# A change to a kernel

A Trainium2 kernel in raw Bass. Each change is traced through the code before it is run; then its result is given, and at the end why.

## The inputs

From the reference program:

~~~python
D_MODEL = 1024
BATCH = 1
SEQ = 512
DEPTH = 1
CHUNK = 64
POOL_WIDTH = 1024
POOL_WINDOWS = (2, 4, 8, 16)
POOL_GROUPS = len(POOL_WINDOWS)
POOL_GROUP_WIDTH = POOL_WIDTH // POOL_GROUPS
HGRN_WIDTH = 1024
HGRN_EXPAND = 128
HGRN_HEADS = HGRN_WIDTH // HGRN_EXPAND
HGRN_HEAD_V = HGRN_WIDTH // HGRN_HEADS
MIX_WIDTH = POOL_WIDTH + HGRN_WIDTH
IN_WIDTH = 2 * POOL_WIDTH + 4 * HGRN_WIDTH
EPS = 1e-6
N_BRANCH = 4
BRANCH_WIDTH = 512
Q_BLOCK = 128
GM_GROUPS = 4
GM_CHUNK = 128
GM_GROUP_DIM = BRANCH_WIDTH // GM_GROUPS
DSA_HEADS = 4
DSA_HEAD_DIM = BRANCH_WIDTH // DSA_HEADS
DSA_LATENT = 128
IDX_HEADS = 4
IDX_DIM = 64
TOPK_MAX = 256
CONV_WIDTH = 3
FOX_HEADS = 4
FOX_HEAD_DIM = BRANCH_WIDTH // FOX_HEADS
W = BRANCH_WIDTH
IN_SPLITS = (
    W, W, W,
    W, DSA_LATENT, IDX_HEADS * IDX_DIM, IDX_DIM, IDX_HEADS, W,
    W, W, W, W,
    W, W, W, FOX_HEADS, W,
    N_BRANCH * D_MODEL,
)
IN_WIDTH_2 = sum(IN_SPLITS)
_drawn_inputs = setup_inputs
def setup_inputs(seed=0):
    out = dict(first_inputs(seed))
    for name, value in second_inputs(seed + 1).items():
        if name != "x":
            out[name + "_2"] = value
    return out
def setup_inputs(seed=0):
    import zlib
    import numpy as np
    out = dict(_drawn_inputs(seed))
    spreads = {}
    factors = {'ada_b': 4.162,
     'pool_scale': 5.148,
     'hgrn_norm_w': 4.024,
     'norm_post_w': 3.37,
     'gm_ln_g_2': 21.889,
     'gm_ln_b_2': 51.127,
     'gm_b_s_2': 10.353,
     'dsa_kv_g_2': 8.0,
     'fox_b_f_2': 29.96}
    for name, (base, spread) in spreads.items():
        noise = np.random.default_rng([zlib.crc32(name.encode()), seed]).standard_normal(out[name].shape)
        drawn = base * np.exp(spread * noise) if base else spread * noise
        out[name] = __import__('jax').numpy.asarray(drawn.astype(out[name].dtype))
    for name, factor in factors.items():
        out[name] = (out[name] * factor).astype(out[name].dtype)
    return out
~~~

## The kernel

This version passes the check below. Parts that the changes do not touch are left out, as marked.

~~~python
import numpy as np
import concourse.bass as bass
from concourse import mybir
from contextlib import ExitStack
P = 128
S = 512
TT = S // P
D = 1024
KT = D // P
HEADS = 8
C = 64
NC = S // C
# ... lines 13 to 22 left out
for kt in range(1, KT):
    FETCH += [("fk", kt)] + [("ada", j) for j in (2 * kt + 2, 2 * kt + 3) if j < 2 * KT]
# ... lines 25 to 38 left out
for j in range(KT):
# ... lines 40 to 42 left out
FETCH += ORDER[KT:]
UNIT = {u: n for n, u in enumerate(ORDER)}
FIRST_PAIR, LAST_PAIR = 2, 2 * KT - 1
# ... lines 46 to 51 left out
HALF = S // 2
T_STEP = {step: i + 1 for i, step in enumerate([(1, "full"), (2, "full"), (1, "lo"), (2, "lo"), (3, "full"), (4, "full"),
                                               (4, "lo"), (3, "lo")])}
M_SPLIT_AT = {("sa", LAST_PAIR): 0, ("sb", LAST_PAIR): 1, ("sc", LAST_PAIR): 2, ("w2", 0): 3}
def raw_done(u):
    if u[0] == "ga" and u[1] >= 2 * FIRST_PAIR:
        return STEP["sc" if u[1] % 2 else "sd", u[1] // 2]
    return STEP[u]
STEP = {u: k for k, u in enumerate(USED)}
ADA_RING = 8
# ... lines 62 to 68 stand in the diff
def wo_pair(j):
    return j if j < 8 else (j + 4) % 8
def ada_count(kind, j):
    return 16 * (kind == "gate_ada") + j + 1
GATES = ("gp", "gh", "az", "bz", "cz", "dz")
PANELS = ("f", "q", "u", "gp", "gh", "bq", "au", "az", "bz", "cc", "cx", "cb", "cz", "dq", "dk", "dz", "ga")
PAIRS = ("pw", "br")
BY_DVE = ("gp", "gh", "pw", "az", "bz", "cz", "dz", "cx", "cb", "br", "w2")
GATE_ORDER = [u for u in USED if u[0] in GATES]
RESULT = {}
# ... lines 79 to 93 left out
def to_split(k):
    if k < KT - 1:
        return [k + 1]
    return [KT, KT + 1, KT + 2] if k == KT - 1 else [k + AHEAD] if k + AHEAD < len(USED) else []
# ... lines 98 to 151 left out
for _name, _n in (("c", 8), ("ada_b", 16), ("pre_w", 8), ("pool_scale", 8), ("lb", 8), ("nw", 1),
                  ("conv_w", 12)):
    PAR[_name] = slice(_at, _at + _n)
    _at += _n
NPAR = _at
def program(nc, dram, out):
    f32, f32r, bf16, i32 = mybir.dt.float32, mybir.dt.float32r, mybir.dt.bfloat16, mybir.dt.int32
    ALU, ACT, AX = mybir.AluOpType, mybir.ActivationFunctionType, mybir.AxisListType
    with ExitStack() as ctx:
# ... lines 161 to 183 left out
        R_HT = take(32768)
        R_B, R_K, R_Q, R_V, R_MP = (take(16384) for _ in range(5))
# ... lines 186 to 192 left out
        decay = small[:, 72:88].rearrange("p (h c) -> p h c", h=HEADS)
        ss_y, rstd_y = small[:, 88:100], small[:, 100:104]
        _c = [104]
        def cols(n):
# ... lines 197 to 199 left out
        ss_h, rstd_h, ss_kv, rstd_kv, ss_o, rstd_o = (cols(n) for n in (4, 4, 4, 4, 8, 8))
        top_max, top_neg, row_sum, row_inv = cols(32), cols(32), cols(32), cols(32)
        bn, bn_mean, rstd_v, cum_q, idx_w, top8, bf_col, pick_f, forget_tok = (
            cols(n) for n in (24, 8, 4, 16, 16, 8, 1, 8, 16))
# ... lines 204 to 208 left out
        hT_full = at("hT_full", R_Q, [P, KT, S])
        hT_hi = at("hT_hi", R_HT, [P, KT, S], f32r)
        hT_lo = at("hT_lo", R_HT + 16384, [P, KT, S], f32r)
# ... lines 212 to 214 left out
        forget_g = at("forget_g", R_B, [P, HEADS, S])
        attn = [at("attn0", R_ATT, [P, HEADS // 2, S]), at("attn1", R_B, [P, HEADS // 2, S])]
        near = [at("near0", R_V + 13312, [P, HEADS // 2 * TT, B]),
                at("near1", R_H + 8192, [P, HEADS // 2 * TT, B])]
        scaled = at("scaled", R_K, [P, 2, HEADS, S])
# ... lines 220 to 305 left out
        acc = [ctx.enter_context(nc.psum_tensor(f"acc{n}", [P, S], f32)) for n in range(4)]
        side = [ctx.enter_context(nc.psum_tensor(f"side{n}", [P, S], f32)) for n in range(4)]
        def sem(name):
            return ctx.enter_context(nc.semaphore(name))
# ... lines 310 to 314 left out
        hi_made, lo_made = sem("hi_made"), sem("lo_made")
# ... lines 316 to 321 left out
        x_rstd, xT_made, xT_copied = sem("x_rstd"), sem("xT_made"), sem("xT_copied")
        mod_summed, h_full, h_hi, h_lo = sem("mod_summed"), sem("h_full"), sem("h_hi"), sem("h_lo")
        x_squared, x0_made, x7_made = sem("x_squared"), sem("x0_made"), sem("x7_made")
# ... lines 325 to 343 left out
        tiles_made, f_heads_made = sem("tiles_made"), sem("f_heads_made")
# ... lines 345 to 373 left out
        def wait_tile(eng, end, t):
            if t < TT - 1:
                eng.wait_ge(tiles_made, (TT - 1) * GROUP_ENDS.index(end) + t + 1)
            else:
                eng.wait_ge(unit_used, STEP[end] + 1)
        def split_at(k):
            if USED[k] == ("bs", 0):
                return first_hi[:, :], first_lo[:, :]
            return w_hi[:, k % SPLITS, :], w_lo[:, k % SPLITS, :]
# ... lines 383 to 397 left out
        def banks_of(p):
            return side if p % 2 == 0 else acc
# ... lines 400 to 407 left out
        def _(sp):
            for kind, j in FETCH:
# ... lines 410 to 421 left out
                if n >= RING:
# ... lines 423 to 425 left out
                    else:
                        sp.wait_ge(lo_made, raw_done(last) + 1)
# ... lines 428 to 440 left out
        def _(pool):
# ... lines 442 to 463 left out
            pool.wait_ge(h_lo, KT)
# ... lines 465 to 473 left out
            pool.wait_ge(ms_made, HEADS)
# ... lines 475 to 496 left out
            for half in (slice(0, S), slice(S, D)):
# ... lines 498 to 502 left out
        def _(act):
# ... lines 504 to 508 left out
            def split_hi(k):
# ... lines 510 to 521 left out
                nc.scalar.activation(split_at(k)[0][:, 0:WIDTH.get(kind, U)], strip_of(k), ACT.Copy).then_inc(hi_made, 1)
# ... lines 523 to 525 left out
            nc.scalar.activation(tmp8, par[:, PAR["c"]], ACT.Exp, scale=-1.0).then_inc(c_exp, 1)
# ... lines 527 to 529 left out
            def rstd_of_x(t):
                then(nc.scalar.activation(rstd[:, t:t + 1], ss[:, t:t + 1], ACT.Ln, scale=1.0 / D, bias=EPS))
                then(nc.scalar.activation(rstd[:, t:t + 1], rstd[:, t:t + 1], ACT.Exp, scale=-0.5))
                nc.scalar.activation(turn_x[:, t, :], ident[:, :], ACT.Copy, scale=rstd[:, t:t + 1]).then_inc(x_rstd, 1)
            act.wait_ge(consts, 2)
            square_x(0)
            rstd_of_x(0)
            act.wait_ge(x_squared, 1)
            rstd_of_x(1)
            for t in (2, 3):
                square_x(t)
                rstd_of_x(t)
            def copy_xT(kt):
# ... lines 543 to 554 stand in the diff
                nc.scalar.activation(hT_full[:, kt, :], src, ACT.Identity, scale=scale, bias=shift).then_inc(h_full, 1)
            def weigh_strips(kt):
                j = 2 * kt
                act.wait_ge(ada_in[j % ADA_RING], 16 * (j // ADA_RING + 1))
                act.wait_ge(mod_summed, kt - 1)
                for strip in BY_ACT[kt]:
                    nc.scalar.activation(ada_acc[:, kt % 2, strip, :], ada_tile(j)[:, strip * 256:(strip + 1) * 256],
                                         ACT.Copy, scale=silu_c[:, strip:strip + 1]).then_inc(strip_weighed, 1)
            split_hi(0)
            modulate_h(0)
            for kt in XT_COPIES:
# ... lines 566 to 568 left out
            def copy_out(dst, result, by, **more):
                nc.scalar.activation(dst, acc[result % 4][:, :], ACT.Copy, **more).then_inc(by, 1)
            def enter_second_block():
                def square_y(t):
                    wait_tile(act, ("wo", 15), t)
                    nc.scalar.activation(y_squares[:, :], acc[(RESULT["wo", 1] + t) % 4][:, :], ACT.Square,
                                         accum_out=ss_y[:, 4 + t:5 + t]).then_inc(y_squared, 1)
                def rstd_of_y(t):
                    act.wait_ge(y_squared, t + 1)
                    then(nc.scalar.activation(rstd_y[:, t:t + 1], ss_y[:, 4 + t:5 + t], ACT.Ln, scale=1.0 / D,
                                              bias=ss_y[:, 8 + t:9 + t]))
                    nc.scalar.activation(rstd_y[:, t:t + 1], rstd_y[:, t:t + 1], ACT.Exp, scale=-0.5).then_inc(y_rstd, 1)
                def rstd_of_x2(t):
                    act.wait_ge(x2_made, t + 1)
                    then(nc.scalar.activation(x2_squares[:, :], x2[t], ACT.Square, accum_out=ss_h[:, t:t + 1]))
                    then(nc.scalar.activation(rstd_h[:, t:t + 1], ss_h[:, t:t + 1], ACT.Ln, scale=1.0 / D, bias=EPS))
                    nc.scalar.activation(rstd_h[:, t:t + 1], rstd_h[:, t:t + 1], ACT.Exp, scale=-0.5).then_inc(x2_rstd, 1)
                def upper_h2(t):
                    for n in (2 * t, 2 * t + 1):
                        act.wait_ge(x2T_made, n + 1)
                        half = n % 2
                        nc.scalar.activation(hT_hi[:, 4 * half:4 * half + 4, t * P:(t + 1) * P],
                                             side[n % 4][:, :].rearrange("p (k s) -> p k s", s=P), ACT.Copy)\
# ... lines 592 to 612 left out
            def side_slot(slot):
                for s in TURN_AT.get(slot, []):
                    n, w = BANK2.index(("turn", s)), (s // 4 % TT + 1) * P
# ... lines 616 to 618 left out
                    nc.scalar.activation(probsT[:, s % 2, 0:w], side[2][:, 0:w], ACT.Copy).then_inc(bank2_read, 1)
                for s in SUM_AT.get(slot, []):
                    if s % 4 == 3:
                        q = s // 4
                        act.wait_ge(summed, s + 1)
                        if s < SPARSE:
                            if q:
                                act.wait_ge(turned, BANK2.index(("up", q - 1)) + 1)
                            nc.scalar.activation(lat_out[:, :], side[3][:, :], ACT.Copy).then_inc(bank3_read, 1)
                        else:
                            tok = slice((q % TT) * P, (q % TT + 1) * P)
                            nc.scalar.activation(y_raw["d"][:, :, tok], side[3][:, :].rearrange("p (h s) -> p h s", s=P),
                                                 ACT.Copy).then_inc(bank3_read, 1)
                if slot in UP_AT:
                    q = UP_AT[slot]
                    n = BANK2.index(("up", q))
                    act.wait_ge(turned, n + 1)
                    nc.scalar.activation(y_raw["b"][:, :, q * P:(q + 1) * P],
                                         side[2][:, :].rearrange("p (h s) -> p h s", s=P), ACT.Copy).then_inc(bank2_read, 1)
                for s in SCORES_AT.get(slot, []):
                    w = (s // 4 % TT + 1) * P
                    act.wait_ge(max_made, s + 1)
                    if s >= 2:
                        act.wait_ge(turned, BANK2.index(("turn", s - 2)) + 1)
                    nc.scalar.activation(probs[:, s % 2, 0:w], side[s % 2][:, 0:w], ACT.Exp, bias=top_neg[:, s:s + 1],
                                         accum_out=row_sum[:, s:s + 1]).then_inc(exp_made, 1)
            def gate_sigmoid(n):
                act.wait_ge(silu_bound, n + 1)
                then(nc.scalar.activation(gate_e(n), gate_e(n), ACT.Ln))
                nc.scalar.activation(gate_e(n), gate_e(n), ACT.Exp, scale=-1.0).then_inc(silu_sig, 1)
            def upper_parts(kind, j, n):
                done_head = n - 2 if n else -1
                if done_head >= 0:
                    act.wait_ge(o_final, done_head + 1)
                    nc.scalar.activation(mixh_hi[done_head], o_sb[:, :], ACT.Copy).then_inc(mixh_hi_made, 1)
                if kind == "gh":
                    act.wait_ge(kT_made, j + 1)
                    wait_freed(act, RESULT["pw", 3] + 1)
                    nc.scalar.activation(mixp_hi[:, j, :], mix_pool[:, j, :], ACT.Copy).then_inc(mixp_hi_made, 1)
            def rstd_of_head(n):
                act.wait_ge(ms_made, n + 1)
                then(nc.scalar.activation(o_sq[:, :], side[3][:, :], ACT.Ln, scale=1.0 / P, bias=EPS))
                nc.scalar.activation(o_sq[:, :], o_sq[:, :], ACT.Exp, scale=-0.5).then_inc(o_rstd, 1)
            def copy_keys(n):
                act.wait_ge(kT_made, n + 1)
                nc.scalar.activation(k_decT[:, :, :], side[0][:, 0:S - P].rearrange("p (t k) -> p t k", t=TT - 1), ACT.Copy)\
# ... lines 665 to 667 left out
            def spread_near(pair):
# ... lines 669 to 671 left out
                for b in range(P // B):
                    nc.scalar.activation(blocks(attn[pair], b, b), near[pair][b * B:(b + 1) * B, :, :], ACT.Copy)
            def copy_outer(m):
                act.wait_ge(scores_made, m + 1)
                pair, l = m // NL, m % NL
                if l == NS:
                    ps = side[LEVEL_BANKS[m][0] % 4]
                    for b in (0, 2):
                        ins = nc.scalar.activation(blocks(attn[pair], b, b + 1),
                                                   ps[b * B:(b + 1) * B, :].rearrange("p (n s) -> p n s", s=B), ACT.Copy)
                    ins.then_inc(outer_copied, 1)
                else:
                    for i, use in enumerate(LEVEL_BANKS[m]):
                        nc.scalar.activation(
                            attn[pair][0:C, 2 * i:2 * i + 2, :].rearrange("p h (t o s) -> p (h t) o s", o=2, s=C)[:, :, 1, :],
                            side[use % 4][0:C, :].rearrange("p (n s) -> p n s", s=C), ACT.Copy).then_inc(outer_copied, 1)
            gates = 0
            finals = [0]
            before = None
# ... lines 691 to 701 stand in the diff
                if before in GATES and (kind, j) != ("wo", 0):
                    gate_sigmoid(gates - 1)
                before = kind
                g = DIFF_AT.get((kind, j))
                if g is not None:
                    act.wait_ge(d_made, g + 1)
                    if g:
                        act.wait_ge(unit_used, STEP["pw", g - 1] + 1)
                    nc.scalar.activation(d_hi[:, :, :], sums[(g + 1) % 2][:, :, 0:S], ACT.Copy).then_inc(d_hi_made, 1)
                for h in GATES_AT.get((kind, j), []):
                    act.wait_ge(f_bound, h + 1)
                    then(nc.scalar.activation(forget_g[:, h, :], forget_g[:, h, :], ACT.Ln))
                    nc.scalar.activation(forget_g[:, h, :], forget_g[:, h, :], ACT.Exp, scale=-1.0).then_inc(f_sig, 1)
# ... lines 715 to 721 left out
                if n in range(HEADS):
                    copy_keys(n)
                upper_parts(kind, j, n)
                if (kind, j) not in EARLIER and (kind, j) not in GROUP_ENDS and k >= KT and kind not in ("sa", "br"):
                    act.wait_ge(unit_used, k + 1)
                if (kind, j) == ("fk", KT - 1):
                    for h in range(HEADS - 1):
                        if h < HEADS - 2:
                            act.wait_ge(f_heads_made, h + 1)
                        else:
                            act.wait_ge(unit_used, k + 1)
                        nc.scalar.activation(forget_g[:, h, :], (acc + side)[h][:, :], ACT.Exp, scale=-1.0)\
                            .then_inc(freed["act"] if h < 4 else side_f_read, 1)
                if kind == "f":
                    nc.scalar.activation(forget_g[:, j, :], acc[RESULT[kind, j] % 4][:, :], ACT.Exp, scale=-1.0)\
                        .then_inc(freed["act"], 1)
                if kind == "q":
                    nc.scalar.activation(queries[:, j, :], acc[RESULT[kind, j] % 4][:, :], ACT.Copy)\
                        .then_inc(freed["act"], 1)
                if kind == "u":
                    if j >= 2:
                        act.wait_ge(d_lo_made, j // 2)
                    nc.scalar.activation(u_pad[:, j % 2, 16:], acc[RESULT[kind, j] % 4][:, :], ACT.Copy)\
                        .then_inc(freed["act"], 1)
                if kind in GATES:
                    if gates:
                        wait_freed(act, RESULT[GATE_ORDER[gates - 1]])
                    nc.scalar.activation(gate_e(gates), acc[RESULT[kind, j] % 4][:, :], ACT.Exp, scale=-1.0)\
# ... lines 750 to 753 left out
                if (kind, j % 4) == ("i", 3):
                    act.wait_ge(d_lo_made, 4)
                    for t in range(TT):
                        r = RESULT["i", j // 4] + t
                        wait_tile(act, (kind, j), t)
                        nc.scalar.activation(values[:, t, (j // 4) * S:(j // 4 + 1) * S], acc[r % 4][:, :], ACT.Copy)\
                            .then_inc(freed["act"], 1)
                if n in range(1, HEADS + 1):
# ... lines 762 to 765 left out
                    nc.scalar.activation(o_sb[:, :], side[3][:, :], ACT.Copy).then_inc(o_squared, 1)
                if (kind, j) == ("wo", 7):
                    for t in range(TT):
                        r = RESULT["wo", 0] + t
                        wait_tile(act, (kind, j), t)
                        nc.scalar.activation(y_left[:, t, :], acc[r % 4][:, :], ACT.Copy).then_inc(freed["act"], 1)
# ... lines 772 to 778 left out
                if (kind, j) == ("bs", 3):
                    for t in range(TT):
                        wait_tile(act, (kind, j), t)
                        nc.scalar.activation(side_tok[:, t, :], acc[(RESULT["bs", 0] + t) % 4][:, 0:SIDE], ACT.Copy)\
# ... lines 783 to 787 left out
                    then(nc.scalar.activation(rstd_kv, ss_kv, ACT.Ln, scale=1.0 / P, bias=EPS))
                    nc.scalar.activation(rstd_kv, rstd_kv, ACT.Exp, scale=-0.5).then_inc(lat_rstd, 1)
                if kind == "bq":
                    copy_out(lat_q[:, j, :], r, freed["act"])
                    if j == 0:
                        act.wait_ge(idxT_made, 1)
                        for n, dst in enumerate((latT[:, :], idx_qT[:, 0, :], idx_qT[:, 1, :], idx_kT[:, :])):
                            nc.scalar.activation(dst, side[n][:, :], ACT.Copy).then_inc(idxT_copied, 1)
                    else:
                        for h in range(4):
# ... lines 798 to 802 left out
                            nc.scalar.activation(relu[:, n % 2, 0:w], side[h][:, 0:w], ACT.Relu, scale=0.125)\
                                .then_inc(relu_made, 1)
                if (kind, j) == ("av", 0):
                    act.wait_ge(latq_made, 1)
                    for h in range(4):
                        nc.scalar.activation(lat_q[:, h, :], side[h][:, :], ACT.Copy, scale=float(P) ** -0.5)\
                            .then_inc(latq_copied, 1)
                if (kind, j) == ("av", 3):
# ... lines 811 to 815 left out
                    then(nc.scalar.activation(rstd_v, bn_mean.rearrange("p (t m) -> p t m", m=2)[:, :, 1], ACT.Ln, bias=EPS))
                    nc.scalar.activation(rstd_v, rstd_v, ACT.Exp, scale=-0.5).then_inc(bn_rstd, 1)
# ... lines 818 to 823 left out
                if kind == "dq":
                    copy_out(fox_q[:, j, :], r, freed["act"], scale=float(P) ** -0.5)
# ... lines 826 to 831 left out
                for _ in range(finals_at(k)):
                    act.wait_ge(y_final, finals[0] + 1)
                    name, kt = FINAL[finals[0]]
                    nc.scalar.activation(y_hi[name][:, kt, :], y_tmp[:, :], ACT.Copy).then_inc(y_hi_made, 1)
# ... lines 836 to 838 left out
                if slot == FORGET_AT:
                    act.wait_ge(fgt_abs, 1)
                    then(nc.scalar.activation(forget[:, 1, :], forget[:, 1, :], ACT.Exp, scale=-1.0))
                    nc.scalar.activation(forget[:, 1, :], forget[:, 1, :], ACT.Ln, bias=1.0).then_inc(fgt_ln, 1)
                    act.wait_ge(fgt_sum, 1)
                    nc.scalar.activation(forget_r[0:4, :], forget[:, 0, :], ACT.Copy, scale=-1.0).then_inc(fgt_hi, 1)
                if kind == "ga":
                    if j >= 2:
                        wait_freed(act, RESULT["br", (j - 2) // 2] + j % 2)
                    nc.scalar.activation(sig[:, j % 2, :], acc[r % 4][:, :], ACT.Sigmoid).then_inc(freed["act"], 1)
                if (kind, j) in (("dq", 2), ("dq", 3)):
                    n = j - 1
                    act.wait_ge(t_step, T_STEP[n, "full"])
                    nc.scalar.activation(t_hi[n][:, :, :], t_full[n][:, :, :], ACT.Copy).then_inc(t_hi_made, 1)
                if (kind, j) == ("ga", 3):
                    act.wait_ge(t_step, T_STEP[4, "full"])
                    nc.scalar.activation(t_hi[4][:, :, :], t_full[4][:, :, :], ACT.Copy).then_inc(t_hi_made, 1)
                    act.wait_ge(t_step, T_STEP[3, "full"])
                    nc.scalar.activation(quarter(hT_hi, 0, 1), t3_full[:, :, :], ACT.Copy).then_inc(t_hi_made, 1)
                p = j - FIRST_PAIR
                if kind == "sa":
# ... lines 860 to 862 left out
                    else:
                        act.wait_ge(t_step, T_STEP[3, "lo"])
                    nc.scalar.activation(gate_a[:, 0:HALF], banks_of(j)[0][:, 0:HALF], ACT.Copy).then_inc(part_kept, 1)
                if kind == "sb":
                    nc.scalar.activation(gate_a[:, HALF:], banks_of(j)[0][:, 0:HALF], ACT.Copy).then_inc(part_kept, 1)
                if kind == "br" and p >= 0:
                    act.wait_ge(part_made, 3 * p + 3)
                    nc.scalar.activation(gate_b[:, :], banks_of(j)[0][:, 0:HALF], ACT.Copy).then_inc(part_kept, 1)
# ... lines 871 to 892 left out
                if (kind, j) == ("w2", 7):
                    act.wait_ge(left_scaled, 1)
                    for t in range(TT):
# ... lines 896 to 898 left out
                        then(nc.scalar.activation(rstd_o[:, t:t + 1], ss_o[:, 4 + t:5 + t], ACT.Ln, scale=1.0 / D,
                                                  bias=rstd_o[:, 4 + t:5 + t]))
# ... lines 901 to 906 left out
        def _(dve):
# ... lines 908 to 958 left out
            def modulate(kt):
                shift, scale = mod[:, kt:kt + 1], mod[:, 8 + kt:9 + kt]
# ... lines 961 to 968 left out
            def lower_h(kt):
                dve.wait_ge(h_full, kt + 1)
                dve.wait_ge(h_hi, kt + 1)
                nc.vector.tensor_tensor(out=hT_lo[:, kt, :], in0=hT_full[:, kt, :], in1=hT_hi[:, kt, :].bitcast(f32),
                                        op=ALU.subtract).then_inc(h_lo, 1)
            def split_lo(k):
# ... lines 975 to 984 left out
                dve.wait_ge(hi_made, k + 1)
                hi, lo = split_at(k)
                nc.vector.tensor_tensor(out=lo[:, 0:width], in0=strip_of(k), in1=hi[:, 0:width].bitcast(f32),
                                        op=ALU.subtract).then_inc(lo_made, 1)
            def combine(k):
# ... lines 990 to 1002 left out
                if kind == "sd":
                    dve.wait_ge(combined, 3 * (n - 1) + 1)
                    dve.wait_ge(lo_made, STEP["sa", j] + 1)
# ... lines 1006 to 1011 left out
            def make_tokens(kind, j):
                hi = {(r, c): quarter(hT_hi, r, c).bitcast(f32) for r in (0, 1) for c in (0, 1)}
                lo = {(r, c): quarter(hT_lo, r, c).bitcast(f32) for r in (0, 1) for c in (0, 1)}
# ... lines 1015 to 1018 left out
                if (kind, j) == ("dq", 2):
                    dve.wait_ge(t_step, T_STEP[1, "full"])
                    then(nc.vector.tensor_tensor(out=full[2], in0=hi[1, 1], in1=full[1], op=ALU.subtract))
                    nc.vector.tensor_tensor(out=full[2], in0=full[2], in1=lo[1, 1], op=ALU.add).then_inc(t_step, 1)
# ... lines 1023 to 1030 left out
                if (kind, j) == ("ga", 2):
                    dve.wait_ge(t_step, T_STEP[2, "lo"])
# ... lines 1033 to 1039 left out
                if (kind, j) == ("br", 1):
                    dve.wait_ge(t_step, T_STEP[3, "full"])
                    dve.wait_ge(t_hi_made, 4)
                    nc.vector.tensor_tensor(out=quarter(hT_lo, 0, 1), in0=t3_full[:, :, :],
                                            in1=quarter(hT_hi, 0, 1).bitcast(f32), op=ALU.subtract).then_inc(t_step, 1)
# ... lines 1045 to 1075 left out
            def window_sums(g):
# ... lines 1077 to 1079 left out
                for r in range(g + 1):
                    dst, shift = sums[r % 2], 1 << r
# ... lines 1082 to 1138 left out
            def finish_gate(n, result, dst):
                dve.wait_ge(silu_sig, n + 1)
                ins = nc.vector.tensor_tensor(out=dst, in0=acc[result % 4][:, :], in1=gate_e(n), op=ALU.mult)
# ... lines 1142 to 1190 left out
            def enter_second_block():
                def make_x2(t):
                    r = RESULT["wo", 1] + t
                    dve.wait_ge(y_rstd, t + 1)
                    then(nc.vector.scalar_tensor_tensor(out=x2[t][:, S:D], in0=acc[r % 4][:, :],
# ... lines 1196 to 1207 left out
                def lower_h2(t):
                    for n in (2 * t, 2 * t + 1):
                        dve.wait_ge(h2_hi_made, n + 1)
                        half = n % 2
                        tiles = (slice(None), slice(4 * half, 4 * half + 4), slice(t * P, (t + 1) * P))
                        nc.vector.tensor_tensor(out=hT_lo[tiles], in0=side[n % 4][:, :].rearrange("p (k s) -> p k s", s=P),
                                                in1=hT_hi[tiles].bitcast(f32), op=ALU.subtract).then_inc(h2_made, 1)
# ... lines 1215 to 1230 left out
            def side_slot(slot):
                for s in SCORES_AT.get(slot, []):
                    w = (s // 4 % TT + 1) * P
                    dve.wait_ge(logits_made, s + 1)
                    col = slice(s, s + 1)
# ... lines 1236 to 1284 left out
            then(nc.vector.tensor_scalar(tmp8, tmp8, 1.0, None, ALU.add))
            then(nc.vector.reciprocal(tmp8, tmp8))
            nc.vector.tensor_tensor(out=silu_c, in0=tmp8, in1=par[:, PAR["c"]], op=ALU.mult).then_inc(silu_made, 1)
            dve.wait_ge(silu_made, 1)
            dve.wait_ge(x_here[1], 16)
            nc.vector.tensor_tensor_reduce(out=squares[:, :], in0=x_in[:, 1, :], in1=x_in[:, 1, :], scale=1.0, scalar=0.0,
                                           op0=ALU.mult, op1=ALU.add, accum_out=ss[:, 1:2]).then_inc(x_squared, 1)
            sum_modulation(0, 0)
            sum_modulation(0, 1)
            modulate(0)
# ... lines 1295 to 1302 stand in the diff
            gates = 0
            finals = [0]
            before = (None, 0)
            for k, (kind, j) in enumerate(USED):
                if k + 1 < KT:
                    modulate(k + 1)
                    if k + 2 < KT:
                        if k:
                            sum_modulation(k + 2, 0)
                        sum_modulation(k + 2, 1)
                    lower_h(k + 1)
# ... lines 1314 to 1369 left out
                if (kind, j) == ("fk", KT - 2):
                    make_constants()
                for h in range(HEADS - 1) if (kind, j) == ("fk", KT - 1) else [7] if kind == "f" else []:
# ... lines 1373 to 1385 left out
                if kind == "pw":
                    dve.wait_ge(unit_used, k + 1)
                    wait_freed(dve, RESULT["gp", 2 * j + 1])
                    for o in range(2):
                        r = RESULT["pw", j] + o
                        nc.vector.scalar_tensor_tensor(out=mix_pool[:, 2 * j + o, :], in0=acc[r % 4][:, :],
# ... lines 1392 to 1395 left out
                if n in range(1, HEADS + 1):
                    split_squares(n - 1)
                if n in range(HEADS):
                    chain_states(n)
                if (kind, j) == ("wo", 10):
                    dve.wait_ge(gate_summed, 2)
                    dve.wait_ge(rows_here, 32)
                    for o in range(2):
                        half = slice(o * S, (o + 1) * S)
# ... lines 1405 to 1579 left out
        def _(pe):
            def weights(k, first=True):
                if first:
                    pe.wait_ge(lo_made, k + 1)
                return split_at(k)
# ... lines 1585 to 1588 left out
            def product(ps, w, x, first, last):
                nc.tensor.matmul(ps, w[0], x[0], start=first, stop=False)
                nc.tensor.matmul(ps, w[0], x[1], start=False, stop=False)
                return nc.tensor.matmul(ps, w[1], x[0], start=False, stop=last)
            def quarters(ps, w, col, x, first=True, last=True):
                for kt in range(4):
                    cols, out_ = slice(col + kt * P, col + (kt + 1) * P), ps[:, 0:HALF]
# ... lines 1596 to 1602 left out
            def strassen(k, kind, j):
# ... lines 1604 to 1618 left out
                if kind == "sb":
                    w = weights(k)
                    if p == 0:
                        pe.wait_ge(t_step, T_STEP[2, "lo"])
# ... lines 1623 to 1625 left out
                if kind == "br":
                    hi, lo = weights(k)
# ... lines 1628 to 1631 left out
                    for o in range(2):
                        if o == 1:
                            w = weights(k + 1)
                            pe.wait_ge(part_kept, 3 * p + 2)
                            if p == 0:
                                pe.wait_ge(t_step, T_STEP[3, "lo"])
                            quarters(ps[0], w, 0, h[0, 1], first=False).then_inc(part_made, 1)
                        name = "abcd"[2 * (j % 2) + o]
                        for kt in range(4):
                            cols = slice((4 * o + kt) * P, (4 * o + kt + 1) * P)
# ... lines 1642 to 1644 left out
                if kind == "sc":
                    w = weights(k)
                    pe.wait_ge(part_kept, 3 * p + 3)
                    if p == 0:
                        pe.wait_ge(t_step, T_STEP[4, "lo"])
# ... lines 1650 to 1654 left out
            def panel(k, kind, j, early=None, midway=None):
                hi, lo = weights(k)
                ps = bank(RESULT[kind, j])
                for kt in range(KT):
# ... lines 1659 to 1662 left out
                    cols = slice(kt * P, (kt + 1) * P)
# ... lines 1664 to 1666 left out
            def token_units(k, kind, j, source, width, x_ready=None, tile_done=None, early=None):
                per, count = TOKEN_UNITS[kind], TOGETHER.get((kind, j), 1)
                for t in range(TT):
# ... lines 1670 to 1673 left out
                    for i in range(count - 1, -1, -1):
                        hi, lo = weights(k - i, t == 0)
# ... lines 1676 to 1687 left out
                        for a in range(2):
                            x = source(2 * ((j - i) % per) + a)
                            cols = slice(a * width, (a + 1) * width)
# ... lines 1691 to 1754 left out
            def head_output(n):
# ... lines 1756 to 1758 left out
                for t in range(TT):
                    cols = slice(t * P, (t + 1) * P)
                    nc.tensor.matmul(side[3][:, cols], values[:, t, n * P:(n + 1) * P], attn[n // 4][:, n % 4, cols],
                                     start=(t == 0), stop=False)
                pe.wait_ge(states_made, n + 1)
                for c in range(1, TT):
                    cols = slice(c * P, (c + 1) * P)
                    ins = nc.tensor.matmul(side[3][:, cols], states[:, c - 1, :], queries[:, n, cols],
# ... lines 1767 to 1787 left out
            def turn(s):
                n = BANK2.index(("turn", s))
# ... lines 1790 to 1795 left out
            def sum_values(s):
                n = BANK2.index(("turn", s))
# ... lines 1798 to 1809 left out
            def logits(s):
# ... lines 1811 to 1813 left out
                tok = slice(q * P, (q + 1) * P)
                if s >= 2:
                    pe.wait_ge(exp_made, s - 1)
                if s < SPARSE:
# ... lines 1818 to 1822 left out
                    bias = sel_of[q] if q else causal16[:, :]
                    ins = nc.tensor.matmul(ps[:, 0:w], ident16[:, :], bias, start=False, stop=True)
# ... lines 1825 to 1834 left out
            def side_slot(slot):
# ... lines 1836 to 1848 left out
                if slot in UP_AT:
                    q = UP_AT[slot]
                    n = BANK2.index(("up", q))
# ... lines 1852 to 1869 left out
            def turn_tile(t, kt):
                return nc.tensor.matmul((acc + side)[kt][:, t * P:(t + 1) * P], x_in[:, t, kt * P:(kt + 1) * P],
                                        turn_x[:, t, :], start=True, stop=True)
            def sum_mod(kt):
                direct, j = BY_PE.get(kt, []), 2 * kt + 1
                if direct:
                    pe.wait_ge(ada_in[j % ADA_RING], 16 * (j // ADA_RING + 1))
                    pe.wait_ge(silu_made, 1)
                if kt:
                    pe.wait_ge(scale_made, kt)
                for o in range(2):
                    ps = side[3][:, 8 * o + kt:8 * o + kt + 1]
                    for strip in direct:
                        at_ = (strip % 4) * 256 + o * P
                        nc.tensor.matmul(ps, ada_tile(j)[:, at_:at_ + P], silu_c[:, strip:strip + 1],
                                         start=(strip == direct[0]), stop=False)
                    pe.wait_ge(mod_ready, kt + 1)
                    ins = nc.tensor.matmul(ps, ada_acc[:, kt % 2, 0, o * P:(o + 1) * P], ones[:, 0:1],
                                           start=not direct, stop=True)
                ins.then_inc(mod_summed, 1)
            for _ in range(EARLY_WORK):
                nc.tensor.matmul(acc[0][:, 0:P], ident[:, :], ident[:, :], start=True, stop=True)
            for t in range(TT):
                if t == TT - 1:
                    sum_mod(0)
                pe.wait_ge(x_rstd, t + 1)
                for kt in range(KT - 1):
                    ins = turn_tile(t, kt)
                    if t == TT - 1:
                        ins.then_inc(xT_made if kt else x0_made, 1)
            pe.wait_ge(scale_made, 1)
            for t in range(TT):
                ins = turn_tile(t, KT - 1)
            ins.then_inc(x7_made, 1)
            for k, (kind, j) in enumerate(USED):
                if (kind, j) in EARLIER:
# ... lines 1906 to 1927 stand in the diff
                          (lambda: transpose_keys(head)) if head in range(HEADS) else None)
                if kind in ("i", "bs", "av", "dv"):
                    token_units(k, kind, j, lambda kt: (hT_hi[:, kt, :], hT_lo[:, kt, :]), SIDE if kind == "bs" else S,
                                x_ready=h2_tile if (kind, j) == ("bs", 2) else None)
                if kind in ("sa", "sb", "sc", "sd") or (kind == "br" and j >= FIRST_PAIR):
                    strassen(k, kind, j)
                elif kind == "br":
                    hi, lo = weights(k)
                    for o in range(2):
                        name = "abcd"[2 * (j % 2) + o]
                        pe.wait_ge(y_made, 1 + FINAL.index((name, 3)))
                        ps = bank(RESULT[kind, j] + o)
                        for kt in range(4):
                            cols = slice((4 * o + kt) * P, (4 * o + kt + 1) * P)
                            ins = product(ps[:, :], (hi[:, cols], lo[:, cols]),
# ... lines 1943 to 1947 left out
                if kind == "pw":
                    pe.wait_ge(d_lo_made, j + 1)
                    hi, lo = weights(k)
                    for o in range(2):
                        ps = bank(RESULT[kind, j] + o)
                        for a in range(2):
                            cols = slice(a * 256 + o * P, a * 256 + (o + 1) * P)
                            ins = product(ps[:, :], (hi[:, cols], lo[:, cols]), (d_hi[:, a, :], d_lo[:, a, :]),
                                          a == 0, a == 1)
                    ins.then_inc(unit_used, 1)
                if kind == "wo":
# ... lines 1959 to 1962 left out
                    def mixed_tile(kt, right=j // 8):
                        kt = 2 * wo_pair(8 * right + kt // 2) + kt % 2
                        return (mixp_hi[:, kt, :], mixp_lo[:, kt, :]) if kt < KT else \
                            (mixh_hi[kt - KT], mixh_lo[:, kt - KT, :])
# ... lines 1967 to 1971 left out
                if head in range(1, HEADS + 1):
                    head_output(head - 1)
                if head in range(HEADS):
# ... lines 1975 to 1987 left out
                if kind == "bq" and j:
                    pe.wait_ge(idxT_copied, 4)
                    w = (j + 1) * P
                    for h in range(4):
                        if j > 1:
                            pe.wait_ge(relu_made, 4 * (j - 2) + h + 1)
                        rows = slice((h % 2) * 64, (h % 2 + 1) * 64)
# ... lines 1995 to 2081 left out
~~~

## The check

Each version is built for the chip and then run in the instruction-level simulator with its race detector on. The run must end, and the outputs must be finite and agree with the reference within bounds. A version can fail by a data race, a semaphore race, a deadlock, NaN or inf, wrong values, a read of memory that it has not written, or a refusal by the build. The simulator fills memory that was never written with NaN and refuses most reads of bytes that still belong to an earlier tile.

## Change 1, to the kernel above

~~~diff
--- before.py
+++ after.py
@@ -62,7 +62,7 @@
 EARLY_WORK = 14
 BY_PE = {1: [6, 7]}
 BY_ACT = {kt: [0, 1] for kt in range(2, KT)}
-XT_COPIES = [1, 2, 7, 3, 4, 5, 6]
+XT_COPIES = [1, 2, 3, 4, 5, 6, 7]
 WIDTH = {"fk": 7 * P, "pw": 512, "bs": 2 * SIDE, "sd": 512}
 TOKEN_UNITS = {"i": 4, "wo": 8, "bs": 4, "av": 4, "dv": 4, "w2": 4}
 GROUP_ENDS = [u for u in USED if u[0] in TOKEN_UNITS and u[1] % TOKEN_UNITS[u[0]] == TOKEN_UNITS[u[0]] - 1]
@@ -543,12 +543,12 @@
                 act.wait_ge(xT_made, kt) if kt < 7 else act.wait_ge(x7_made, 1)
                 nc.scalar.activation(hT_full[:, kt, :], (acc + side)[kt][:, :], ACT.Copy).then_inc(xT_copied, 1)
             def modulate_h(kt):
-                if kt == 0:
-                    act.wait_ge(h_full, 1)
-                    nc.scalar.activation(hT_hi[:, 0, :], hT_full[:, 0, :], ACT.Copy).then_inc(h_hi, 1)
-                    return
                 act.wait_ge(scale_made, kt + 1)
                 scale, shift = scale_a[:, kt:kt + 1], mod[:, kt:kt + 1]
+                if kt == 0:
+                    act.wait_ge(x0_made, 1)
+                    nc.scalar.activation(hT_hi[:, 0, :], acc[0][:, :], ACT.Identity, scale=scale, bias=shift).then_inc(h_hi, 1)
+                    return
                 act.wait_ge(xT_copied, XT_COPIES.index(kt) + 1)
                 src = hT_full[:, kt, :]
                 nc.scalar.activation(hT_hi[:, kt, :], src, ACT.Identity, scale=scale, bias=shift).then_inc(h_hi, 1)
@@ -691,11 +691,11 @@
             for k, (kind, j) in enumerate(USED):
                 if k + 2 < KT:
                     weigh_strips(k + 2)
-                if k + 1 < KT:
-                    modulate_h(k + 1)
                 if (kind, j) not in (("wo", 14), ("wo", 15)):
                     for later_k in to_split(k):
                         split_hi(later_k)
+                if k + 1 < KT:
+                    modulate_h(k + 1)
                 n = HEAD_AT.get((kind, j))
                 if n is not None and n >= 2:
                     rstd_of_head(n - 2)
@@ -1295,8 +1295,8 @@
             dve.wait_ge(scale_made, 1)
             dve.wait_ge(x0_made, 1)
             nc.vector.tensor_scalar(hT_full[:, 0, :], acc[0][:, :], scale_a[:, 0:1], mod[:, 0:1], ALU.mult, ALU.add)                .then_inc(h_full, 1)
+            lower_h(0)
             split_lo(0)
-            lower_h(0)
             sum_modulation(1, 0)
             sum_modulation(1, 1)
             sum_modulation(2, 0)
@@ -1906,22 +1906,48 @@
                     continue
                 head = HEAD_AT.get((kind, j))
                 if kind == "fk":
-                    hi, lo = weights(k)
-                    pe.wait_ge(h_lo, j + 1)
-                    for h in range(HEADS - 1):
-                        cols = slice(h * P, (h + 1) * P)
-                        if j == 0:
+                    hi, lo = split_at(k)
+                    def head_part(h, w, x, start, stop):
+                        return nc.tensor.matmul((acc + side)[h][:, :], w[:, h * P:(h + 1) * P], x[:, j, :],
+                                                start=start and j == 0, stop=stop and j == KT - 1)
+                    def upper(h):
+                        return head_part(h, hi, hT_hi, True, False)
+                    def lower_x(h):
+                        return head_part(h, hi, hT_lo, False, False)
+                    def lower_w(h):
+                        return head_part(h, lo, hT_hi, False, True)
+                    pe.wait_ge(hi_made, k + 1)
+                    pe.wait_ge(h_hi, j + 1)
+                    if j == 0:
+                        pe.wait_ge(h_full, 1)
+                        for h in range(HEADS - 1):
                             if h:
                                 pe.wait_ge(xT_copied, XT_COPIES.index(h) + 1)
-                        ins = product((acc + side)[h][:, :], (hi[:, cols], lo[:, cols]), (hT_hi[:, j, :], hT_lo[:, j, :]),
-                                      j == 0, j == KT - 1)
-                        if j == KT - 1 and h < HEADS - 2:
-                            ins.then_inc(f_heads_made, 1)
-                        if h == 2 and j == 0:
-                            pe.wait_ge(xT_copied, XT_COPIES.index(7) + 1)
-                            sum_mod(1)
-                        if h == 4 and j + 2 < KT:
-                            sum_mod(j + 2)
+                            upper(h)
+                            if h >= 1:
+                                pe.wait_ge(h_lo, 1)
+                                lower_x(h - 1)
+                            if h >= 3:
+                                pe.wait_ge(lo_made, 1)
+                                lower_w(h - 3)
+                        lower_x(HEADS - 2)
+                        pe.wait_ge(xT_copied, XT_COPIES.index(7) + 1)
+                        sum_mod(1)
+                        for h in range(HEADS - 4, HEADS - 1):
+                            ins = lower_w(h)
+                    else:
+                        for h in range(HEADS - 1):
+                            upper(h)
+                        if j + 1 < KT:
+                            sum_mod(j + 1)
+                        pe.wait_ge(h_lo, j + 1)
+                        for h in range(HEADS - 1):
+                            lower_x(h)
+                        pe.wait_ge(lo_made, k + 1)
+                        for h in range(HEADS - 1):
+                            ins = lower_w(h)
+                            if j == KT - 1 and h < HEADS - 2:
+                                ins.then_inc(f_heads_made, 1)
                     ins.then_inc(unit_used, 1)
                 if kind in PANELS:
                     panel(k, kind, j, (lambda: head_mean_squares(head - 2)) if head in range(2, HEADS) else None,
~~~

### Trace

1. Hunks in order.
 - `XT_COPIES` becomes `[1..7]`: order of `copy_xT`, and thresholds on `xT_copied`.
 - `modulate_h(0)`: ACT now reads `acc[0]` with `scale_a`/`mod` after `scale_made`, `x0_made`; it no longer waits on `h_full`.
 - ACT loop: `split_hi` is moved ahead of `modulate_h(k + 1)`.
 - DVE: `lower_h(0)` is moved ahead of `split_lo(0)`.
 - PE `fk`: products are split into three passes over banks `(acc + side)[0..6]`, with waits on `hi_made`, `h_hi`, `h_full`, `h_lo`, `lo_made`; `sum_mod` is moved.

2. Does the new copy order break a threshold? `copy_xT(kt)` increments `xT_copied` in list order, so kt=1 gives 1, kt=3 gives 3, kt=7 gives 7. All printed users compute `XT_COPIES.index(h) + 1`: PE asks 1..6 for h=1..6 and 7 before `sum_mod(1)`. `modulate_h(7)` asks 7. The copy of bank 7 waits `x7_made`; PE reaches it after `scale_made >= 1`, which DVE gives in `modulate(0)`. Nothing in that chain needs `xT_copied`. The loop body after `for kt in XT_COPIES:` is left out. Copies 3..6 may now run beside the tile-7 transposes, which write `side[3]`, while the copies read other banks; copies 1 and 2 already ran so. The counts agree.

3. `modulate_h(0)`. ACT waits `scale_made >= 1` and `x0_made >= 1`, then reads `acc[0]`, `scale_a[:, 0:1]`, `mod[:, 0:1]`. DVE's own `tensor_scalar` uses the same columns after the same two waits, so they are written by then. ACT may read PSUM, Identity with pointer scale and bias is the form already used for kt > 0, and f32r is the same destination type. `hT_hi[0]` has one writer. The values: `hT_lo = hT_full - hT_hi`, so an ACT rounding that differs slightly from DVE's two-step result is taken up by lo. Values close.

4. Both engines now read `acc[0]` with nothing between them. Is that a fault? Neither access writes, so no bytes depend on the order. The Trainium skill's PSUM page states that VectorE and ScalarE reads of one bank and quadrant at once raise a collision on silicon, reads against reads included. Both are released by `scale_made` reaching 1, so overlap is likely. On a chip this is a real hazard. The check is the simulator's race detector; no printed line shows whether it counts two reads as a conflict. The question stays open and is weighed last.

5. Who next writes `acc[0]`? PE `upper(0)` with start, after `h_hi >= 1` (ACT read complete) and `h_full >= 1` (DVE read complete). For h=1..6 the write follows the `xT_copied` count of that bank. The added `h_full` wait covers the DVE read that `h_hi` alone would not.

6. Can `h_full >= 1` be met by the wrong increment? Its incrementers are DVE for kt=0 and ACT in `modulate_h(1..7)`. ACT's first needs `scale_made >= 2`, from DVE `modulate(1)`, which needs the sum that PE makes in `sum_mod(1)`. PE issues that after its own `h_full` wait. DVE's `lower_h(0)` wait precedes it in program order too. So only the DVE increment can satisfy the waits for 1. `h_hi` is incremented by ACT alone.

7. The j=0 loop by hand. h=0: `upper(0)`. h=1: `upper(1)`, `lower_x(0)`. h=3: `upper(3)`, `lower_x(2)`, `lower_w(0)`. h=6: `upper(6)`, `lower_x(5)`, `lower_w(3)`. After: `lower_x(6)`, then `lower_w(4)`, `(5)`, `(6)`. Every head gets the three terms once. Seven heads occupy seven separate banks, so one start does not clear another group's bits. `side[3]` is head 7's bank and is left to `sum_mod`.

8. For j=1..7: uppers with start false, then lower_x, then lower_w with stop only at j=7. `ins` is the last `lower_w(6)`, which increments `unit_used`; matmuls complete in program order by the tensor engine page, so the slot release is sound. At j=7, `f_heads_made` goes to 6 for h=0..5, and ACT asks 1..6 for h=0..5 and `unit_used` for h=6. Counts match.

9. Readiness of weights: hi passes wait `hi_made >= k + 1`, the lower_w passes `lo_made >= k + 1`, and lower_x waits `h_lo >= j + 1`. Each operand is covered before its first read.

10. `sum_mod` coverage: 0 in the turn loop, 1 in unit 0, then j+1 for units 1..6, giving 2..7. Eight in all, in order, so `mod_summed` ends at 8. Does delaying it starve anyone? Unit j needs `h_hi >= j + 1`, from `modulate_h(j)`, needing `scale_made >= j + 1`, needing `sum_mod(j)`: unit j-1. For j=1 that is unit 0; for j=7, unit 6. No cycle.

11. `weigh_strips(k + 2)` waits `mod_summed >= k + 1`, or `sum_mod(k)`: for k=0 the turn loop, for k=1 unit 0, for k=5 unit 4. The ACT loop at k can then go on. DVE at k runs `modulate(k + 1)`, satisfied in unit k, then prepares `sum_modulation(k + 2)`, used in unit k+1. At k=5 it prepares 7, used in unit 6. `ada_acc` slot kt%2: slot 0's second use (kt=2) follows `sum_mod(0)` on ACT by `mod_summed >= 1`. Closed.

12. `sum_mod(1)` overwrites columns of `side[3]`: the copy of tile 7 is ordered by `xT_copied >= 7`. Later ones wait `scale_made >= kt`, so DVE has read the previous sums.

13. ACT reorder: at k, `split_hi(k + 1)` comes before `modulate_h(k + 1)`. It needs the strip and a free slot; its waits are left out. A slot's previous user is an earlier unit, and units up to k need only `modulate_h` up to k. The fetch of `fk` k+1 sits behind ada tiles up to 2k+3, at k=6 ada 15, whose ring predecessor is ada 7 (mod 3, unit 2). No cycle.

14. DVE reorder: `lower_h(0)` waits `h_full` 1 from DVE just before and `h_hi` 1 from ACT, which precedes all copies and does not need `split_lo(0)`. `split_lo(0)` then needs `hi_made` 1, already issued ahead of `modulate_h(0)`. DVE resumes.

15. Weighing: deadlock, counts, semaphore origins and accumulation flags all close. The riskiest new access is ACT's read of `acc[0]` beside DVE's. The later overwrite is closed by `pe.wait_ge(h_full, 1)` with `pe.wait_ge(h_hi, j + 1)`, and the pair of reads changes no bytes. If the detector counts read against read in one bank, a PSUM conflict would be the first failure. The likelier forecast is a pass, with that reservation.

Verdict before the run: it passes the check (chance of passing: 62 in 100).

### Result

The version failed with a data race.

~~~text
PsumBankConflict: PSUM bank conflict (core 0): Activation READ(acc0) and the earlier DVE READ(acc0) both use PSUM bank 0, partitions 0-31, and nothing orders them: the earlier instruction is DVE instruction #19 and engine Activation is only synchronized with DVE instructions through #18.
Prior Instruction I-2714 : DVE TensorScalarPtr wait:S[x0_made]>=1 out=[dt.float32@hT_full_67_set:[[4096, 128], [1, 512]]] in=[dt.float32@acc0_set:[[512, 128], [1, 512]], dt.float32@small_56_set+40:[[384, 128], [1, 1]], dt.float32@small_56_set+24:[[384, 128], [1, 1]]] op0=AluOpType.mult reverse0=False op1=AluOpType.add reverse1=False apply_transpose=False is_tensor_scalar_addr=False is_scalar_tensor_tensor=False is_tensor_tensor_scan=False negate_second_output=False  update:S[h_full]++1
Current Instruction I-709 : ACT Activation wait:S[x0_made]>=1 out=[dt.float32r@hT_hi_68_set:[[4096, 128], [1, 512]]] in=[dt.float32@acc0_set:[[512, 128], [1, 512]], dt.float32@small_56_set+24:[[384, 128], [1, 1]], dt.float32@small_56_set+40:[[384, 128], [1, 1]], 0] func=ActivationFunctionType.Identity  update:S[h_hi]++1
~~~

## Trying a fix

Step 4 found this fault. The current `Activation` is `modulate_h(0)` and the earlier DVE instruction #19 is the `tensor_scalar` that increments `h_full`. ACT is synchronized only through #18, so a wait for `h_full` at 1 must stand before its `acc[0]` read.

~~~diff
--- before.py
+++ after.py
@@ -548,4 +548,5 @@
                 if kt == 0:
                     act.wait_ge(x0_made, 1)
+                    act.wait_ge(h_full, 1)
                     nc.scalar.activation(hT_hi[:, 0, :], acc[0][:, :], ACT.Identity, scale=scale, bias=shift).then_inc(h_hi, 1)
                     return
~~~

The wait orders ACT's bank 0 read after DVE's read. DVE reaches its increment from `scale_made` and `x0_made` alone, so no cycle arises, and ACT's own `h_full` increments come later in its program. The direct PSUM read, the three passes and the reordered splits stay. The remaining risk is a second fault that the first hid, most likely in the moved `sum_mod` or the slot waits of left-out lines; the printed counts close, so a pass is likelier. Chance of passing: 80 in 100.

The patched version passed the check.

The run confirms that the added wait orders the two reads; the patched version was not run on a chip. It cures the fault and gives up the overlap on tile 0: ACT follows DVE again. "must stand" is too strong: DVE waiting for `h_hi` first would also order them. "from `scale_made` and `x0_made` alone" is false: DVE waits earlier for `silu_made` and `x_here[1]` too. "slot waits of left-out lines" was a guess.

## Why change 1 failed

The rule that decides the case is on the Trainium skill's PSUM page: two engines on one bank and quadrant at once collide, reads against reads included. No byte needs to be written. Before the change, `act.wait_ge(h_full, 1)` held ACT back, and ACT read `hT_full[:, 0, :]` in SBUF, so DVE alone read `acc[0]` there.

On a chip the results can go wrong if the reads overlap: the page reports `PSUM_COLLISION` with status 1004 and mostly wrong data for colliding readers. This kernel on a chip: not run.

The trace in hindsight. Step 4 reached the exact pair and called the hazard real, but left it open because "no printed line shows whether it counts two reads as a conflict". The cited rule makes no exception for reads, and the removed `act.wait_ge(h_full, 1)` was the only printed order between DVE's bank read and ACT's first action on tile 0. That was enough to forecast the failure.

Step 15 then ranked the pair by "changes no bytes", which is a test for a memory race and not for a bank collision. Its closing waits, `pe.wait_ge(h_full, 1)` and `pe.wait_ge(h_hi, j + 1)`, hold back PE's later write only; they do not order ACT against DVE. Step 3 stands; its "after the same two waits" shows that the operands are written, and it also leaves the two reads free to overlap. The counts in steps 2, 7, 8, 10 and 11 recount correctly. Step 7's "`side[3]` is head 7's bank" is false: `if kind == "f":` reads that head from `acc[RESULT[kind, j] % 4]`, and in the `fk` units `side[3]` serves transposed tile 7 and then `sum_mod`. The failure does not turn on this. The patched version keeps ACT's direct read of `acc[0]`, the three-pass `fk` code and the new `XT_COPIES`.

To carry over. When a change adds an engine's access to a PSUM bank, or drops a wait between two engines that use one, require an order between their accesses to the same bank and quadrant, even if both only read. Moving a source from an SBUF copy back to the bank it came from is one such change.
